# A change to a kernel

A Trainium2 kernel in raw Bass. Each change is traced through the code before it is run; then its result is given, and at the end why.

## The inputs

From the reference program:

~~~python
D_MODEL = 1024
BATCH = 1
SEQ = 512
DEPTH = 1
GRID_W = 64
CTX_LEN = 256
MIX_WIDTH = D_MODEL
FOURIER_HEAD_DIM = 64
FOURIER_WIDTH = MIX_WIDTH // 4
FOURIER_HEADS = FOURIER_WIDTH // FOURIER_HEAD_DIM
SSD_WIDTH = MIX_WIDTH - FOURIER_WIDTH
SSD_HEAD_DIM = 64
SSD_HEADS = SSD_WIDTH // SSD_HEAD_DIM
SSD_GROUPS = 4
SSD_STATE = 128
GROUP_STATE = SSD_GROUPS * SSD_STATE
CONV_WIDTH = 3
CHUNK = 128
D_FF = 2816
N_MOD = 9
MACARON_WEIGHT = 0.5
EPS = 1e-6
CONV_DIM = GROUP_STATE + SSD_WIDTH + GROUP_STATE
PROJ_WIDTH = FOURIER_WIDTH + SSD_WIDTH + CONV_DIM + 2 * SSD_HEADS
DEPTH_2 = 2
HEAD_DIM = 64
BLOCK = 128
ROPE_THETA = 10000.0
FOX_HEADS = 8
DSA_HEADS = 8
IDX_HEADS = 4
IDX_DIM = 64
DSA_TOPK_MAX = 256
RET_HEADS = 8
SWA_Q_HEADS = 8
SWA_KV_HEADS = 2
SWA_WINDOW = 128
N_BRANCH = 4
BRANCH_WIDTH = 8 * HEAD_DIM
N_IN = sum(COL_SIZES)
_drawn_inputs = setup_inputs
def setup_inputs(seed=0):
    out = dict(first_inputs(seed))
    for name, value in second_inputs(seed + 1).items():
        if name != "x":
            out[name + "_2"] = value
    return out
def setup_inputs(seed=0):
    import zlib
    import numpy as np
    out = dict(_drawn_inputs(seed))
    spreads = {}
    factors = {'conv_b': 2.938,
     'd_skip': 3.075,
     'forget_bias_2': 40.416,
     'ret_norm_2': 6.945,
     'attn_sinks_2': 97.107,
     'ffn_norm_2': 3.054,
     'conv_b_2': 5.849,
     'final_norm_2': 21.71}
    for name, (base, spread) in spreads.items():
        noise = np.random.default_rng([zlib.crc32(name.encode()), seed]).standard_normal(out[name].shape)
        drawn = base * np.exp(spread * noise) if base else spread * noise
        out[name] = jnp.asarray(drawn.astype(out[name].dtype))
    for name, factor in factors.items():
        out[name] = (out[name] * factor).astype(out[name].dtype)
    return out
~~~

## The kernel

This version passes the check below. Parts that the changes do not touch are left out, as marked.

~~~python
from contextlib import ExitStack
import numpy as np
import concourse.bass as bass
from concourse import mybir
F32 = mybir.dt.float32
F32R = mybir.dt.float32r
ALU = mybir.AluOpType
ACT = mybir.ActivationFunctionType
AX = mybir.AxisListType
D = 1024
L = 512
LC = 256
FF = 2816
NH = 12
# ... lines 15 to 17 left out
Z0, C0, XS0, B0, DT0 = 256, 1024, 1536, 2304, 2816
QA, KA, VA, FA, QB, KB, VB, QI, KI, WI, QC, KC, VC, GC, QD, KD, VD, GT = (
    0, 512, 1024, 1536, 1544, 2056, 2120, 2184, 2440, 2504, 2508, 3020, 3532, 4044, 4556, 5068, 5196, 5324)
def plan():
    s = []
    def fm(key, pieces):
        s.append((key, tuple(pieces), 0, 8, sum(p[3] for p in pieces)))
    def cols(key, name, i, at, n):
        for c in range(0, n, 128):
            fm(key, [(name, i, at + c, 128)])
    def tm(key, pieces):
        n = sum(p[3] for p in pieces)
        if 8 * n <= CAP:
            s.append((key, tuple(pieces), 0, 8, n))
        else:
            s.append((key, tuple(pieces), 0, 4, n))
            s.append((key, tuple(pieces), 4, 4, n))
    def ffn(n, g_name, g_at, u_name, u_at, d_name, i):
        for g in range(2):
            for j in range(11 * g, 11 * g + 11):
                fm(n, [(g_name, i, g_at + 128 * j, 128)])
                fm(n, [(u_name, i, u_at + 128 * j, 128)])
            for m in range(8):
                s.append((n, ((d_name, i, 128 * m, 128),), 11 * g, 6, 128))
                s.append((n, ((d_name, i, 128 * m, 128),), 11 * g + 6, 5, 128))
# ... lines 43 to 53 stand in the diff
        w2 = "w_in_2"
        def branch(n):
            if n == 0:
                cols("gt", w2, l, GT, 1024)
                after_first()
            for m in range(0, 8, 2):
                if n > 0:
                    cols("gt", w2, l, GT + 1024 * n + 128 * m, 256)
                s.append(("br", (("w_branch_2", (l, n), 128 * m, 256),), 0, 4, 256))
        def after_first():
            cols("qd", w2, l, QD, 512)
            cols("kc", w2, l, KC, 512)
            tm("vc", [(w2, l, VC, 256)])
            tm("vc", [(w2, l, VC + 256, 256)])
        cols("qi", w2, l, QI, 256)
        fm("kbi", [(w2, l, KI, 64), (w2, l, KI, 64)])
        fm("kbi", [(w2, l, KB, 64), (w2, l, KB, 64)])
        tm("vbwf", [(w2, l, VB, 64), (w2, l, WI, 4), (w2, l, FA, 8)])
# ... lines 72 to 88 left out
def offsets(stream):
    at, where, out = 0, {}, []
    for _, pieces, k0, nk, nc_ in stream:
# ... lines 92 to 110 left out
CAT = {}
_n = 0
for _k, _w in CON:
    CAT[_k] = _n
# ... lines 115 to 154 left out
class Eng:
# ... lines 156 to 162 left out
    def do(self, fn, after=(), inc=True):
        self.wait(after)
        if not inc:
            fn(self.e)
            return None
        self.n += 1
        fn(self.e).then_inc(self.sem, 1)
        return (self.sem, self.n)
    def now(self):
        return (self.sem, self.n)
# ... lines 173 to 191 left out
class Ring:
    def __init__(self, aps):
        self.slots, self.i = [Slot(a) for a in aps], 0
    def take(self):
        for _ in self.slots:
            s = self.slots[self.i % len(self.slots)]
            self.i += 1
            if not s.out:
                s.out = True
                return s
        raise AssertionError("all slots of a ring are held")
def chain(*gens):
    for g in gens:
        yield from g
def program(nc, WS, AW, XT, CT, FW, PR, CN, OUT):
    STREAM = plan()
    OFF, _ = offsets(STREAM)
    ctx = ExitStack()
    names = [0]
    def sbuf(stack, shape, dt=F32):
        names[0] += 1
        return stack.enter_context(nc.sbuf_tensor(f"b{names[0]}", shape, dt))
    with ctx:
        def sem(n):
            return ctx.enter_context(nc.semaphore(n))
        P = Eng(nc.tensor, sem("s_pe"))
        A = Eng(nc.scalar, sem("s_act"))
        V = Eng(nc.vector, sem("s_dve"))
        G = Eng(nc.gpsimd, sem("s_pool"))
        S = Eng(nc.sync, sem("s_sp"))
# ... lines 222 to 226 left out
        def pool(fn, after):
            return G.do(fn, [after, G.now()])
        def dma(eng, out, in_, after=()):
            k = didx[0] % ND
            didx[0] += 1
            eng.wait([after, (dsem[k], dcount[k])] if dcount[k] else after)
            dcount[k] += 16
            eng.e.dma_start(out, in_).then_inc(dsem[k], 16)
            return (dsem[k], dcount[k])
# ... lines 236 to 239 left out
        HH = sbuf(ctx, [128, 8, L], F32R)
        HL = sbuf(ctx, [128, 8, L], F32R)
# ... lines 242 to 249 left out
        T = Ring([sbuf(ctx, [128, 512]) for _ in range(5)])
        TB = Ring([sbuf(ctx, [128, 512]) for _ in range(5)])
        PSt = [ctx.enter_context(nc.psum_tensor(f"ps{i}", [128, 512], F32)) for i in range(8)]
        PS = Ring(PSt[0:6])
        PY = Ring(PSt[6:8])
        def pv(name, i=0, n=1):
            return par[:, PAT[name] + i:PAT[name] + i + n]
        st = {"dma": 0, "split": 0, "use": 0}
        raw_tok, raw_free, split_tok, split_free = {}, [[] for _ in range(NR)], {}, [[] for _ in range(NS)]
        def pump_dma(limit):
            while st["dma"] < min(limit, len(STREAM)):
                c = st["dma"]
                _, _, _, nk, n = STREAM[c]
                k = c % NR
                S.wait(raw_free[k])
# ... lines 265 to 268 left out
        def pump_split(limit):
            while st["split"] < min(limit, len(STREAM)):
                c = st["split"]
                _, _, _, nk, n = STREAM[c]
# ... lines 273 to 283 left out
        def next_w(key):
# ... lines 285 to 287 left out
            _, _, k0, nk, n = STREAM[c]
# ... lines 289 to 297 left out
        def barrier():
            t = [e.now() for e in (P, A, V, G) if e.n] + [(dsem[k], dcount[k]) for k in range(ND) if dcount[k]]
            for e in (P, A, V, G):
                e.wait(t)
            return t
        bg = {"gen": None, "rate": 0.0, "due": 0.0}
        def tick(us):
            gen = bg["gen"]
            if gen is None:
                return
            bg["due"] += us * bg["rate"]
            while bg["due"] >= 1.0:
                bg["due"] -= 1.0
# ... lines 311 to 322 stand in the diff
            t = None
            for k in ks:
                a = after(k)
                for n, (u, v) in enumerate(((0, 0), (0, 1), (1, 0))):
                    begin, end = first and k == ks[0] and n == 0, k == ks[-1] and n == 2
                    t = P.do(lambda e: e.matmul(ps, lhs(k)[u], rhs(k)[v], start=begin, stop=last and end),
                             [a, ps_free if begin else None], inc=end)
                if k != ks[-1]:
                    tick(3 * ps.shape[-1] / 2400.0)
            tick(3 * ps.shape[-1] / 2400.0)
            return t
        def fm_tile(key, nk, src, rdy, N):
            b, k = PS.take(), 0
            while k < nk:
                w = next_w(key)
                t = mm3(b[:, 0:N], b.free, lambda i: (w.hi[:, i - k, :], w.lo[:, i - k, :]), src,
                        list(range(k, k + w.nk)), lambda i: [w.tok, rdy[i]], k == 0, k + w.nk == nk)
# ... lines 340 to 342 left out
        def lin_fm(key, count, src, rdy, N, evac, nk=8):
            for m in range(count):
                b, t = fm_tile(key, nk, src, rdy, N)
                evac(m, b, t)
                yield
        def lin_tm(key, count, src, rdy, nb, evac):
            for c in range(count):
                banks, k = [PS.take() for _ in range(nb)], 0
                while k < 8:
                    w = next_w(key)
                    for tb in range(nb):
                        b = banks[tb]
                        t = mm3(b[:, 0:w.n], b.free,
                                lambda i: tuple(x[:, 128 * tb:128 * tb + 128] for x in src(i)),
                                lambda i: (w.hi[:, i - k, :], w.lo[:, i - k, :]), list(range(k, k + w.nk)),
                                lambda i: [w.tok, rdy[i]], k == 0, k + w.nk == 8)
                        if tb == nb - 1:
                            done_w(w, t)
                        if k + w.nk == 8:
                            evac(c, tb, b, t)
                    k += w.nk
                yield
        def split(hi, lo, x, after, scale=1.0):
            a = A.do(lambda e: e.activation(hi, x, ACT.Copy, scale=scale), after)
            v = V.do(lambda e: e.scalar_tensor_tensor(lo, x, scale, hi.bitcast(F32), ALU.mult, ALU.subtract)
                     if scale != 1.0 else e.tensor_tensor(lo, x, hi.bitcast(F32), ALU.subtract), [after, a])
            return [a, v]
# ... lines 370 to 372 left out
        class Norm:
            def __init__(self, N, n=8):
                self.b, self.N, self.n, self.i, self.held = PY.take(), N, n, 0, None
            def add(self, tile, tok):
# ... lines 377 to 380 left out
            def flush(self):
                if self.held is None:
                    return
                q, a = self.held
                self.held = None
                i = self.i
                self.i += 1
                self.p = P.do(lambda e: e.matmul(self.b[:, 0:self.N], ones, q[:, 0:self.N], start=(i == 0),
                                                 stop=(i == self.n - 1)), [a, c_tok, self.b.free if i == 0 else None])
                q.free = [self.p]
# ... lines 391 to 396 left out
        def prenorm(tiles, toks, N, gain, shift, free, out, HH, HL):
# ... lines 398 to 402 left out
            for i in range(8):
# ... lines 404 to 408 left out
                else:
                    a = A.do(lambda e: e.activation(HH[:, i, 0:N], q[:, 0:N], ACT.Identity, bias=shift(i)),
                             [v, free, m_tok])
                    v2 = V.do(lambda e: e.scalar_tensor_tensor(
# ... lines 413 to 419 left out
        def addnorm(dst, dtoks, tiles, toks, N, gain, nr, out):
            r, t = nr.finish()
            for i in range(8):
# ... lines 423 to 425 left out
                v2 = V.do(lambda e: e.tensor_tensor(dst[i], dst[i], q[:, 0:N], ALU.add), [v, dtoks[i]])
# ... lines 427 to 431 left out
        def src_of(hi, lo, N):
            return lambda k: (hi[:, k, 0:N], lo[:, k, 0:N])
        hsrc = src_of(HH, HL, L)
# ... lines 435 to 444 left out
        def ada(ring, blocks):
            pend, todo = [], [(n, kp) for n in blocks for kp in range(4)]
            def load():
                if todo:
                    n, kp = todo.pop(0)
                    s = ring.take()
                    pend.append((n, kp, s, dma(S, s[:, :], AW[4 * n + kp], s.free)))
            for _ in range(len(ring.slots)):
                load()
            while pend:
                n, kp, s, tk = pend.pop(0)
# ... lines 456 to 487 left out
        def shift(idx, which):
            return lambda i: mod[:, 8 * idx + i, which:which + 1]
        def gain(i):
            return lambda t: gn[:, i, t:t + 1]
        def parg(name, at=0):
            return lambda t: pv(name, at + t)
        def ffn(key, ph, Y, ytok, src, rdy, N, conv=None, norm=None):
            hh = sbuf(ph, [128, 11, N], F32R)
            hl = sbuf(ph, [128, 11, N], F32R)
            for g in range(2):
                hr = []
                for j in range(11):
# ... lines 500 to 510 left out
                    else:
# ... lines 512 to 521 left out
                        v1 = taps(bg, tg, q, jj)
# ... lines 523 to 525 left out
                        v2 = taps(b, t, h, jj + 22)
# ... lines 527 to 544 left out
        def softplus(x, tmp, after):
            ab, u, w, d = tmp
            v = V.do(lambda e: e.tensor_scalar(ab, x, -1.0, None, ALU.mult), after)
            v = V.do(lambda e: e.tensor_tensor(ab, ab, x, ALU.min), [v])
            a = A.do(lambda e: e.activation(u, ab, ACT.Exp), [v])
            v = V.do(lambda e: e.tensor_scalar(w, u, 1.0, None, ALU.add), [a])
            a = A.do(lambda e: e.activation(ab, w, ACT.Ln), [v])
            v = V.do(lambda e: e.tensor_scalar(d, w, -1.0, 1e-30, ALU.add, ALU.max), [v])
            v = V.do(lambda e: e.reciprocal(w, d), [v, a])
            v = V.do(lambda e: e.tensor_tensor(ab, ab, w, ALU.mult), [v, a])
            v = V.do(lambda e: e.tensor_tensor(ab, ab, u, ALU.mult), [v])
            v = V.do(lambda e: e.scalar_tensor_tensor(d, u, -0.5, u, ALU.mult, ALU.mult), [v])
            v = V.do(lambda e: e.tensor_tensor(d, d, u, ALU.add), [v])
            v = V.do(lambda e: e.tensor_tensor(d, d, ab, ALU.max), [v])
            return V.do(lambda e: e.scalar_tensor_tensor(x, x, 0.0, d, ALU.max, ALU.add), [v])
        def conv_silu(out, b, t, ch, N, after):
            w0, w1, w2 = (pv("conv_w", 14 * r + ch) for r in range(3))
            o = T.take()
            a = A.do(lambda e: e.activation(o[:, 0:N], b[:, 0:N], ACT.Identity, bias=pv("conv_b", ch), scale=w1),
                     [t, o.free])
            v = V.do(lambda e: e.scalar_tensor_tensor(o[:, 1:N], b[:, 0:N - 1], w0, o[:, 1:N], ALU.mult, ALU.add), [a])
            v = V.do(lambda e: e.scalar_tensor_tensor(o[:, 0:N - 1], b[:, 1:N], w2, o[:, 0:N - 1], ALU.mult, ALU.add),
                     [v])
            b.free = [v]
            a = A.do(lambda e: e.activation(out, o[:, 0:N], ACT.Silu), [v, after])
            o.free = [a]
            return a
        def turn(dst, src, nb, after):
            b = PS.take()
            for i in range(nb):
                p = P.do(lambda e: e.transpose(b[:, 128 * i:128 * i + 128], src[:, 128 * i:128 * i + 128], ident),
                         [after, b.free if i == 0 else None, c_tok], inc=(i == nb - 1))
            a = A.do(lambda e: e.activation(dst, b[:, 0:128 * nb].rearrange("p (i n) -> p i n", i=nb), ACT.Copy), [p])
            b.free = [a]
            return a, p
        def upto(strip, j, lo, n, ofs=0):
            at = 385 + lo - 128 * j + ofs
            return strip[:, at:at + n]
        pump_dma(NR)
        x = tiles_of(X)
        with ExitStack() as ph:
# ... lines 586 to 590 left out
            barrier()
        cstk = ExitStack()
        CX = sbuf(cstk, [128, 8, LC])
        HC = sbuf(cstk, [128, 8, LC], F32R)
        LW = sbuf(cstk, [128, 8, LC], F32R)
        dcx = dma(A, CX[:, :, :], CT.rearrange("p (t n) -> p t n", t=8))
        cx = tiles_of(CX)
        rdyc = []
        ystk = ExitStack()
        yx, ytx = sbuf(ystk, [128, 8, L]), [None] * 8
        with ExitStack() as ph:
            ring = Ring([sbuf(ph, [128, 1024]) for _ in range(2)])
            nx = Norm(L)
            def side():
                yield from prenorm(cx, [dcx] * 8, LC, gain(6), shift(0, 1), [], rdyc, HC, LW)
                yield from ada(ring, range(4, 18))
# ... lines 607 to 612 left out
            barrier()
        toks, rdy = [], []
        with ExitStack() as ph:
            yc, ytc = sbuf(ph, [128, 8, LC]), [None] * 8
            hold = {}
            def side():
                yield from addnorm(x, [d2] * 8, tiles_of(yx), ytx, L, gain(1), nx, toks)
                yield from prenorm(x, toks, L, gain(2), shift(3, 0), [P.now()], rdy, HH, HL)
                hold["n"] = Norm(LC)
            class Late:
                def add(self, tile, tok):
                    hold["n"].add(tile, tok)
            run(ffn("ffn1c", ph, yc, ytc, src_of(HC, LW, LC), rdyc, LC, norm=Late()), side(), 0.3)
            toks_c = []
            run(addnorm(cx, [dcx] * 8, tiles_of(yc), ytc, LC, gain(7), hold["n"], toks_c))
            barrier()
        ystk.close()
        mx = ExitStack()
        h0 = sbuf(mx, [128, 2, 4, 192])
        nalog = sbuf(mx, [128, 24])
        dt = sbuf(mx, [128, 4, 24])
# ... lines 634 to 646 stand in the diff
        with ExitStack() as ph:
            strips = sbuf(ph, [128, 1800])
            cdt = sbuf(ph, [128, 2, 24])
            cda = sbuf(ph, [128, 2, 24])
            wg = sbuf(ph, [128, 2, 24])
            tmp = sbuf(ph, [128, 4, 4, 24])
            xw = sbuf(ph, [128, 2, 2, 192])
# ... lines 654 to 756 stand in the diff
                a = conv_silu(o[:, 0:LC], b, t, 4 + m, LC, o.free)
                dst = xt[:, :, 128 * m:128 * m + 128] if m < 6 else bt[:, :, 128 * (m - 6):128 * (m - 6) + 128]
                a2, p = turn(dst, o, 2, a)
                o.free = [p]
                tt.append(a2)
            def csums():
                v = softplus(cdt[:, :, :], [tmp[:, i, 0:2, :] for i in range(4)], cdts)
                for i in range(2):
                    v = V.do(lambda e: e.tensor_tensor(cda[:, i, :], cdt[:, i, :], nalog[:, :], ALU.mult), [v])
                yield
                for i in range(2):
                    for d, (strip, js, o) in enumerate(((sb_, range(i, 2), 1), (sf, range(0, i + 1), -1))):
                        js = list(js)
                        b = PS.take()
                        for j in js:
                            p = P.do(lambda e: e.matmul(b[:, 0:12], upto(strip, j, 128 * i, 128, o),
                                                        cda[:, j, 12 * d:12 * d + 12],
                                                        start=(j == js[0]), stop=(j == js[-1])),
                                     [v, b.free if j == js[0] else None])
                        a = A.do(lambda e: e.activation(wg[:, i, 12 * d:12 * d + 12], b[:, 0:12], ACT.Exp), [p])
# ... lines 777 to 784 stand in the diff
                    for i in range(2):
                        for r in range(3):
                            h = 3 * g + r
                            v = V.do(lambda e: e.tensor_scalar(
                                xw[:, d, i, 64 * r:64 * r + 64], xt[:, i, 64 * h:64 * h + 64],
                                wg[:, i, 12 * d + h:12 * d + h + 1], None, ALU.mult), [sums_tok["w"], tt, pfree[d]])
                    b = PS.take()
                    for i in range(2):
                        p = P.do(lambda e: e.matmul(b[:, 0:192], bt[:, i, 128 * g:128 * g + 128], xw[:, d, i, :],
                                                    start=(i == 0), stop=(i == 1)), [v, tt, b.free if i == 0 else None])
                    pfree[d] = [p]
# ... lines 796 to 818 stand in the diff
        def group(g):
            gt_[g] = []
            for i in range(4):
                b = PS.take()
                p = P.do(lambda e: e.matmul(b[:, :], bT[:, g, 128 * i:128 * i + 128], cT[:, g, :],
                                            start=True, stop=True), [btt[g], ct[g], b.free])
                a = A.do(lambda e: e.activation(gg[:, i, :], b[:, :], ACT.Copy), [p, gfree[0]])
                b.free = [a]
                gt_[g].append(a)
        def head(h):
            g, r, hp = h // 3, h % 3, h % 2
            if hp == 0:
                ybs[h // 2] = PY.take()
            yb = ybs[h // 2]
            art = []
            for d in range(2):
                b = PS.take()
                for n, part in enumerate((arh, arl)):
                    p = P.do(lambda e: e.matmul(b[:, :], idr[0:12, h:h + 1].to_broadcast([12, 128]), part[:, d, :],
                                                start=(n == 0), stop=(n == 1)),
                             [sums_tok["row", d], i_tok, b.free if n == 0 else None], inc=n == 1)
                a = A.do(lambda e: e.activation(ar[:, hp, d, :], b[:, :], ACT.Copy), [p, arfree[hp]])
                b.free = [a]
# ... lines 842 to 848 stand in the diff
            state["art", h] = art
        def u1(h, i):
            hp, hf, hb = h % 2, h, 12 + h
            lo, hi = 128 * i, 128 * i + 128
            q, dg = TB.take(), TB.take()
            art = state["art", h]
            V.do(lambda e: e.scalar_tensor_tensor(dg[:, 0:128], ar[:, hp, 0, lo:hi], acol[:, i, hf:hf + 1], mf,
                                                  ALU.subtract, ALU.add), [art, act_, dm, dg.free])
            v = V.do(lambda e: e.scalar_tensor_tensor(dg[:, 128:256], ar[:, hp, 1, lo:hi], acol[:, i, hb:hb + 1], mb,
                                                      ALU.subtract, ALU.add))
            al = None
            if i > 0:
                al = A.do(lambda e: e.activation(q[:, 0:lo], ar[:, hp, 1, 0:lo], ACT.Exp, bias=nacol[:, i, hb:hb + 1]),
                          [art, act_, q.free])
            if i < 3:
                al = A.do(lambda e: e.activation(q[:, hi:512], ar[:, hp, 0, hi:512], ACT.Exp,
                                                 bias=nacol[:, i, hf:hf + 1]), [art, act_, q.free])
# ... lines 866 to 868 left out
        def u2(h, i):
# ... lines 870 to 872 left out
            m_ = T.take()
            v = V.do(lambda e: e.tensor_scalar(dg[:, 0:128], dg[:, 256:384], dt[:, i, hf:hf + 1], None, ALU.mult), [a])
            if i > 0:
                V.do(lambda e: e.scalar_tensor_tensor(m_[:, 0:lo], q[:, 0:lo], dt[:, i, hb:hb + 1], gg[:, i, 0:lo],
                                                      ALU.mult, ALU.mult), [al, m_.free, gt_[h // 3]])
            v = V.do(lambda e: e.scalar_tensor_tensor(dg[:, 0:128], dg[:, 384:512], dt[:, i, hb:hb + 1], dg[:, 0:128],
                                                      ALU.mult, ALU.add), [v])
            if i < 3:
                w = V.do(lambda e: e.scalar_tensor_tensor(m_[:, hi:512], q[:, hi:512], dt[:, i, hf:hf + 1],
                                                          gg[:, i, hi:512], ALU.mult, ALU.mult),
                         [al, m_.free, gt_[h // 3]])
            v = V.do(lambda e: e.tensor_tensor(dg[:, 0:128], dg[:, 0:128], gg[:, i, lo:hi], ALU.mult),
                     [v, gt_[h // 3]])
            v = V.do(lambda e: e.scalar_tensor_tensor(m_[:, lo:hi], ident, pv("dskip", h), dg[:, 0:128],
                                                      ALU.mult, ALU.add), [v, m_.free])
            q.free = dg.free = [v]
            gfree[0] = [v]
            state[h, i] = (m_, v)
        def u3(h, i):
# ... lines 892 to 922 stand in the diff
                q = TB.take()
                a = A.do(lambda e: e.activation(q[:, :], sz[:, 3 * hf_ + i, :], ACT.Square),
                         [ztoks[3 * hf_ + i], q.free])
                sq.append((q, a))
            done = []
            for o, seq in enumerate([[(0, 0, 128, 0, 128, True, False), (1, 0, 64, 0, 128, False, True)],
                                     [(0, 0, 128, 0, 64, True, False), (1, 0, 64, 0, 64, False, True),
                                      (2, 0, 128, 64, 128, True, False), (1, 64, 128, 64, 128, False, True)],
                                     [(1, 64, 128, 0, 128, True, False), (2, 0, 128, 0, 128, False, True)]]):
                b = PS.take()
# ... lines 933 to 935 left out
                done.append(p)
                q2 = T.take()
# ... lines 938 to 946 left out
        barrier()
        mx.close()
        cstk.close()
        with ExitStack() as ph:
# ... lines 951 to 961 left out
            barrier()
        with ExitStack() as ph:
# ... lines 964 to 970 left out
            barrier()
        for l in range(2):
            with ExitStack() as ph:
                cs = sbuf(ph, [128, 1024])
# ... lines 975 to 985 left out
                nFh, nFl = yh[0:8, 0, :], yl[0:8, 0, :]
                wi = sbuf(ph, [128, 4, 4])
                stat = sbuf(ph, [128, 32, 5])
                cos, sin = cs[:, 0:512], cs[:, 512:1024]
                cm, band = cmb[:, 0:512], cmb[:, 512:768]
                dc = [dma(A, cs[:, :], CN[:, CAT["cos"]:CAT["cos"] + 1024]),
                      dma(A, cmb[:, :], CN[:, CAT["cm"]:CAT["cm"] + 768]),
# ... lines 993 to 1009 stand in the diff
                        toks_[m] = A.do(lambda e: e.activation(dst[:, m, :], b[:, :], ACT.Copy), [t])
                        b.free = [toks_[m]]
                    return ev
                def keep_tm(dst, toks_, w, free=None):
                    def ev(c, tb, b, t):
                        a = A.do(lambda e: e.activation(dst[:, tb, 256 * c:256 * c + w], b[:, 0:w], ACT.Copy),
                                 [t, free])
                        b.free = [a]
                        toks_.append(a)
                    return ev
                def heads(qT, kT, vt, q_tok, k_tok, v_tok, kof, vof, mask, spans, yt, yfree, extra=None, sink=None):
                    units = [(t, j, p_) for t in range(4) for j in range(4) for p_ in range(2)]
                    state, banks = {}, {}
                    def s1(u):
                        t, j, p_ = units[u]
# ... lines 1025 to 1027 left out
                        rows = slice(64 * p_, 64 * p_ + 64)
# ... lines 1029 to 1032 left out
                        if extra is not None:
                            for k, row in enumerate((nFh, nFl)):
                                p = P.do(lambda e: e.matmul(b[:, 0:n], idr[0:8, h:h + 1].to_broadcast([8, 128]),
                                                            row[:, lo:hi], start=False, stop=(k == 1)), [extra],
                                         inc=k == 1)
# ... lines 1038 to 1071 left out
                    def s3(u):
# ... lines 1073 to 1077 left out
                        yb = banks[t]
# ... lines 1079 to 1099 left out
                def select(j):
                    n = 128 * (j + 1)
                    sc = T.take()
                    for h in range(4):
                        rows = slice(64 * (h % 2), 64 * (h % 2) + 64)
# ... lines 1105 to 1134 left out
                def retention(yt, yfree, D0, D1):
                    units = [(h, i) for h in range(8) for i in range(4)]
                    state, banks, dhs = {}, {}, {}
                    ring = Ring([D0, D1])
                    def c1(u):
# ... lines 1140 to 1144 left out
                        rows = slice(64 * (h % 2), 64 * (h % 2) + 64)
# ... lines 1146 to 1151 left out
                        s, tk = dhs[h]
# ... lines 1153 to 1158 left out
                    def c2(u):
# ... lines 1160 to 1163 left out
                        yb = banks[h // 2]
# ... lines 1165 to 1169 left out
                    def norm(t):
                        yb, p = banks[t], state["p"]
# ... lines 1172 to 1245 left out
                strip = flat_mg[:, 0:900]
                lf = flat_mg[:, 1024:1056].rearrange("p (a b) -> p a b", a=4)
                tmp = flat_mg[:, 1056:1184].rearrange("p (i a b) -> p i a b", i=4, a=4)
# ... lines 1249 to 1323 left out
                barrier()
            with ExitStack() as ph:
                Y, yt = sbuf(ph, [128, 8, L]), [None] * 8
                run(ffn("ffnb", ph, Y, yt, hsrc, rdy, L, conv=l))
                toks = [V.do(lambda e: e.tensor_tensor(x[i], x[i], Y[:, i, :], ALU.add), [yt[i], toks[i]])
# ... lines 1329 to 1332 left out
                barrier()
# ... lines 1334 to 1338 left out
        for i in range(8):
# ... lines 1340 to 1342 left out
            tk = dma(S, OUT[:, 512 * i:512 * i + 512], q[:, :], [v])
            q.free = [tk]
            ot.append(tk)
        S.wait(ot)
        assert st["use"] == len(STREAM)
def kernel(**inputs):
# ... lines 1349 to 1353 left out
    def cols(v, n):
        return v.reshape(n, 128).T
# ... lines 1356 to 1362 left out
    for (_, pieces, k0, nk, n), at in zip(stream, off):
        if at in done:
            continue
        done.add(at)
        dst = ws[at:at + 128 * nk * n].reshape(128, nk, n)
# ... lines 1368 to 1398 left out
~~~

## The check

Each version is built for the chip and then run in the instruction-level simulator with its race detector on. The run must end, and the outputs must be finite and agree with the reference within bounds. A version can fail by a data race, a semaphore race, a deadlock, NaN or inf, wrong values, a read of memory that it has not written, or a refusal by the build. The simulator fills memory that was never written with NaN and refuses most reads of bytes that still belong to an earlier tile.

## Change 1, to the kernel above

~~~diff
--- before.py
+++ after.py
@@ -43,11 +43,11 @@
     ffn("ffn1", "ffn1_w_gate", 0, "ffn1_w_up", 0, "ffn1_w_down", 0)
     ffn("ffn1c", "ffn1_w_gate", 0, "ffn1_w_up", 0, "ffn1_w_down", 0)
     tm("dt", [("w_in", 0, DT0, 24)])
-    tm("uf", [("w_in", 0, 0, 256)])
-    cols("z", "w_in", 0, Z0, 768)
+    cols("xbc", "w_in", 0, C0, 1792)
     tm("cdt", [("w_in", 0, DT0, 24)])
     cols("cxb", "w_in", 0, XS0, 1280)
-    cols("xbc", "w_in", 0, C0, 1792)
+    cols("z", "w_in", 0, Z0, 768)
+    tm("uf", [("w_in", 0, 0, 256)])
     cols("wo", "w_out", 0, 0, 1024)
     ffn("ffn2", "ffn2_w_gate", 0, "ffn2_w_up", 0, "ffn2_w_down", 0)
     for l in range(2):
@@ -311,12 +311,17 @@
                 bg["gen"] = None
                 next(gen, None)
                 bg["gen"] = gen
+        pending = []
+        def flush():
+            while pending:
+                pending.pop(0)()
         def run(fore, back=(), rate=0.0):
             back = iter(back)
             bg.update(gen=back, rate=rate, due=0.0)
             for _ in fore:
                 pass
             bg["gen"] = None
+            flush()
             for _ in back:
                 pass
         def mm3(ps, ps_free, lhs, rhs, ks, after, first=True, last=True):
@@ -634,13 +639,27 @@
         da = sbuf(mx, [128, 4, 24])
         acol = sbuf(mx, [128, 4, 24])
         nacol = sbuf(mx, [128, 4, 24])
-        arh = sbuf(mx, [12, 2, L], F32R)
-        arl = sbuf(mx, [12, 2, L], F32R)
+        arow = sbuf(mx, [12, 2, L])
         masks = sbuf(mx, [128, 256])
         sz = sbuf(mx, [128, 6, L])
-        fm = sbuf(mx, [128, 2, L])
+        dd = sbuf(mx, [128, 256])
+        fw = sbuf(mx, [128, 2, 128])
         a = A.do(lambda e: e.activation(nalog[:, :], pv("alog", 0, 24), ACT.Exp), [d0])
         na_tok = V.do(lambda e: e.tensor_scalar(nalog[:, :], nalog[:, :], -1.0, None, ALU.mult), [a])
+        cT = sbuf(mx, [128, 4, L])
+        bT = sbuf(mx, [128, 4, L])
+        xtx = sbuf(mx, [128, 4, 768])
+        ct, xtt, btt = [None] * 4, [None] * 6, [None] * 4
+        def ev_x(m, b, t):
+            if m < 4:
+                ct[m] = conv_silu(cT[:, m, :], b, t, m, L, None)
+            elif m < 10:
+                o = T.take()
+                a = conv_silu(o[:, :], b, t, m, L, o.free)
+                xtt[m - 4], p = turn(xtx[:, :, 128 * (m - 4):128 * (m - 4) + 128], o, 4, a)
+                o.free = [p]
+            else:
+                btt[m - 10] = conv_silu(bT[:, m - 10, :], b, t, m, L, None)
         dm = dma(A, masks[:, :], CN[:, CAT["mf"]:CAT["mf"] + 256])
         mf, mb = masks[:, 0:128], masks[:, 128:256]
         zt = [None] * 6
@@ -654,103 +673,53 @@
             strips_t = dma(A, strips[:, :], CN[:, CAT["sf"]:CAT["sf"] + 1800])
             ds = [strips_t]
             sf, sb_ = strips[:, 0:900], strips[:, 900:1800]
-            with ExitStack() as p2:
-                tab = sbuf(p2, [128, 4096])
-                dd = sbuf(p2, [128, 256])
-                uf = sbuf(p2, [128, 4, 256])
-                fw = sbuf(p2, [128, 2, 128])
-                pcs = sbuf(p2, [128, 2, 512])
-                arow = sbuf(p2, [12, 2, L])
-                dtab = [dma(A, tab[:, :], CN[:, CAT["cl"]:CAT["cl"] + 4096]),
-                        dma(A, dd[:, :], CN[:, CAT["dc"]:CAT["dc"] + 256])]
-                z = V.do(lambda e: e.memset(fw[:, :, :], 0.0))
-                dfw = [dma(A, fw[64 * (h % 2):64 * (h % 2) + 64, h // 2, 64 * (h % 2):64 * (h % 2) + 64], FW[h], [z])
-                       for h in range(4)]
-                def fourier():
-                    pfree = [None, None]
-                    for m in range(2):
-                        pt = []
-                        for cs in range(2):
-                            b = PS.take()
-                            for i in range(4):
-                                p = P.do(lambda e: e.matmul(
-                                    b[:, :], uf[:, i, 128 * m:128 * m + 128],
-                                    tab[:, 2048 * cs + 512 * i:2048 * cs + 512 * i + 512],
-                                    start=(i == 0), stop=(i == 3)), [ut, dtab, b.free if i == 0 else None], inc=i == 3)
-                            a = A.do(lambda e: e.activation(pcs[:, cs, :], b[:, :], ACT.Copy), [p, pfree[cs]])
-                            b.free = [a]
-                            pt.append(a)
-                            yield
+            ddd = [dma(A, dd[:, :], CN[:, CAT["dc"]:CAT["dc"] + 256])]
+            z = V.do(lambda e: e.memset(fw[:, :, :], 0.0))
+            dfw = [dma(A, fw[64 * (h % 2):64 * (h % 2) + 64, h // 2, 64 * (h % 2):64 * (h % 2) + 64], FW[h], [z])
+                   for h in range(4)]
+            def ev_dt(dst, out):
+                def ev(c, tb, b, t):
+                    v = V.do(lambda e: e.tensor_tensor(dst[:, tb, :], b[:, 0:24], pv("dtb", 0, 24), ALU.add), [t])
+                    b.free = [v]
+                    out.append(v)
+                return ev
+            def sums():
+                v = softplus(dt[:, :, :], [tmp[:, i, :, :] for i in range(4)], dts)
+                for i in range(4):
+                    v = V.do(lambda e: e.tensor_tensor(da[:, i, :], dt[:, i, :], nalog[:, :], ALU.mult),
+                             [v, na_tok])
+                sums_tok["dt"] = v
+                yield
+                for i in range(4):
+                    for d, (strip, js) in enumerate(((sf, range(0, i + 1)), (sb_, range(i, 4)))):
+                        js = list(js)
                         b = PS.take()
-                        for cs in range(2):
-                            p = P.do(lambda e: e.matmul(b[:, :], dd[:, 128 * cs:128 * cs + 128], pcs[:, cs, :],
-                                                        start=(cs == 0), stop=(cs == 1)),
-                                     [pt, b.free if cs == 0 else None])
-                            pfree[cs] = [p]
-                        q = T.take()
-                        a = A.do(lambda e: e.activation(q[:, :], b[:, :], ACT.Copy), [p, q.free])
-                        b.free = [a]
-                        yield
-                        b = PS.take()
-                        p = P.do(lambda e: e.matmul(b[:, :], fw[:, m, :], q[:, :], start=True, stop=True),
-                                 [a, dfw, b.free])
-                        q.free = [p]
-                        fmt.append(A.do(lambda e: e.activation(fm[:, m, :], b[:, :], ACT.Copy), [p]))
-                        b.free = [fmt[-1]]
-                        yield
-                def ev_dt(dst, out):
-                    def ev(c, tb, b, t):
-                        v = V.do(lambda e: e.tensor_tensor(dst[:, tb, :], b[:, 0:24], pv("dtb", 0, 24), ALU.add), [t])
-                        b.free = [v]
-                        out.append(v)
-                    return ev
-                def ev_uf(c, tb, b, t):
-                    a = A.do(lambda e: e.activation(uf[:, tb, :], b[:, 0:256], ACT.Copy), [t])
-                    b.free = [a]
-                    ut.append(a)
-                def ev_z(m, b, t):
-                    zt[m] = A.do(lambda e: e.activation(sz[:, m, :], b[:, :], ACT.Silu), [t])
-                    b.free = [zt[m]]
-                def sums():
-                    v = softplus(dt[:, :, :], [tmp[:, i, :, :] for i in range(4)], dts)
-                    for i in range(4):
-                        v = V.do(lambda e: e.tensor_tensor(da[:, i, :], dt[:, i, :], nalog[:, :], ALU.mult),
-                                 [v, na_tok])
-                    sums_tok["dt"] = v
+                        for j in js:
+                            p = P.do(lambda e: e.matmul(
+                                b[:, 0:12], upto(strip, j, 128 * i, 128), da[:, j, 12 * d:12 * d + 12],
+                                start=(j == js[0]), stop=(j == js[-1])),
+                                [v, ds, b.free if j == js[0] else None])
+                        v1 = V.do(lambda e: e.tensor_copy(acol[:, i, 12 * d:12 * d + 12], b[:, 0:12]), [p])
+                        v2 = V.do(lambda e: e.tensor_scalar(nacol[:, i, 12 * d:12 * d + 12], b[:, 0:12], -1.0, None,
+                                                            ALU.mult), [p])
+                        b.free = [v1, v2]
                     yield
-                    for i in range(4):
-                        for d, (strip, js) in enumerate(((sf, range(0, i + 1)), (sb_, range(i, 4)))):
-                            js = list(js)
-                            b = PS.take()
-                            for j in js:
-                                p = P.do(lambda e: e.matmul(
-                                    b[:, 0:12], upto(strip, j, 128 * i, 128), da[:, j, 12 * d:12 * d + 12],
-                                    start=(j == js[0]), stop=(j == js[-1])),
-                                    [v, ds, b.free if j == js[0] else None])
-                            v1 = V.do(lambda e: e.tensor_copy(acol[:, i, 12 * d:12 * d + 12], b[:, 0:12]), [p])
-                            v2 = V.do(lambda e: e.tensor_scalar(nacol[:, i, 12 * d:12 * d + 12], b[:, 0:12], -1.0, None,
-                                                                ALU.mult), [p])
-                            b.free = [v1, v2]
-                        yield
-                    sums_tok["col"] = [v1, v2]
-                    for d, strip in enumerate((sf, sb_)):
-                        b = PS.take()
-                        for j in range(4):
-                            p = P.do(lambda e: e.matmul(b[0:12, :], da[:, j, 12 * d:12 * d + 12],
-                                                        upto(strip, j, 0, 512), start=(j == 0), stop=(j == 3)),
-                                     [ds, b.free if j == 0 else None])
-                        r = V.do(lambda e: e.tensor_copy(arow[:, d, :], b[0:12, :]), [p])
-                        b.free = [r]
-                        sums_tok["row", d] = split(arh[:, d, :], arl[:, d, :], arow[:, d, :], [r])
-                        yield
-                ut, fmt, dts, sums_tok = [], [], [], {}
-                rdyc = []
-                run(chain(lin_tm("dt", 1, hsrc, rdy, 4, ev_dt(dt, dts)), lin_tm("uf", 1, hsrc, rdy, 4, ev_uf)),
-                    prenorm(cx, toks_c, LC, gain(8), shift(3, 1), [P.now()], rdyc, HC, LW), 3.0)
-                run(lin_fm("z", 6, hsrc, rdy, L, ev_z), chain(sums(), fourier()), 2.5)
-                barrier()
-            xt = sbuf(ph, [128, 2, 768])
-            bt = sbuf(ph, [128, 2, 512])
+                sums_tok["col"] = [v1, v2]
+                for d, strip in enumerate((sf, sb_)):
+                    b = PS.take()
+                    for j in range(4):
+                        p = P.do(lambda e: e.matmul(b[0:12, :], da[:, j, 12 * d:12 * d + 12],
+                                                    upto(strip, j, 0, 512), start=(j == 0), stop=(j == 3)),
+                                 [ds, b.free if j == 0 else None])
+                    r = V.do(lambda e: e.tensor_copy(arow[:, d, :], b[0:12, :]), [p])
+                    b.free = [r]
+                    rows.append(r)
+                    yield
+            dts, sums_tok, rdyc, rows = [], {}, [], []
+            run(lin_tm("dt", 1, hsrc, rdy, 4, ev_dt(dt, dts)))
+            szf = sz[:, :, :].rearrange("p a b -> p (a b)")
+            xt = szf[:, 0:1536].rearrange("p (a b) -> p a b", a=2)
+            bt = szf[:, 1536:2560].rearrange("p (a b) -> p a b", a=2)
             tt, cdts = [], []
             def ev_c(m, b, t):
                 o = T.take()
@@ -777,8 +746,12 @@
                         b.free = [a]
                         yield
                 sums_tok["w"] = V.do(lambda e: e.tensor_tensor(wg[:, :, :], wg[:, :, :], cdt[:, :, :], ALU.mult), [a])
+            def side():
+                yield from prenorm(cx, toks_c, LC, gain(8), shift(3, 1), [P.now()], rdyc, HC, LW)
+                yield from sums()
+            run(lin_fm("xbc", 14, hsrc, rdy, L, ev_x), side(), 0.5)
             run(lin_tm("cdt", 1, src_of(HC, LW, LC), rdyc, 2, ev_dt(cdt, cdts)))
-            run(lin_fm("cxb", 10, src_of(HC, LW, LC), rdyc, LC, ev_c), csums(), 1.0)
+            run(lin_fm("cxb", 10, src_of(HC, LW, LC), rdyc, LC, ev_c), csums(), 0.5)
             pfree = [None, None]
             for g in range(4):
                 for d in range(2):
@@ -796,23 +769,64 @@
                     h0t = A.do(lambda e: e.activation(h0[:, d, g, :], b[:, 0:192], ACT.Copy), [p])
                     b.free = [h0t]
             barrier()
-        cT = sbuf(mx, [128, 4, L])
-        bT = sbuf(mx, [128, 4, L])
-        xt = sbuf(mx, [128, 4, 768])
+        arh, arl = (t[0:12, :, :].rearrange("p (d a) n -> p d (a n)", d=2)[:, :, 0:L] for t in (HC, LW))
+        for d in range(2):
+            sums_tok["row", d] = split(arh[:, d, :], arl[:, d, :], arow[:, d, :], rows)
         gg = CX[:, :, :].rearrange("p (a b) n -> p a (b n)", b=2)
         ar = sbuf(mx, [128, 2, 2, L])
-        ct, xtt, btt = [None] * 4, [None] * 6, [None] * 4
-        def ev_x(m, b, t):
-            if m < 4:
-                ct[m] = conv_silu(cT[:, m, :], b, t, m, L, None)
-            elif m < 10:
-                o = T.take()
-                a = conv_silu(o[:, :], b, t, m, L, o.free)
-                xtt[m - 4], p = turn(xt[:, :, 128 * (m - 4):128 * (m - 4) + 128], o, 4, a)
-                o.free = [p]
-            else:
-                btt[m - 10] = conv_silu(bT[:, m - 10, :], b, t, m, L, None)
-        run(lin_fm("xbc", 14, hsrc, rdy, L, ev_x))
+        uf = sbuf(mx, [128, 4, 256])
+        tabs = Ring([sbuf(mx, [128, 512]) for _ in range(3)])
+        ut, rdy8 = [], [None] * 8
+        def fourier():
+            todo, held = [(m, cs, i) for m in range(2) for cs in range(2) for i in range(4)], []
+            def load():
+                if todo:
+                    _, cs, i = todo.pop(0)
+                    s, at = tabs.take(), CAT[("cl", "sl")[cs]] + 512 * i
+                    held.append((s, dma(S, s[:, :], CN[:, at:at + 512], s.free)))
+            for _ in range(3):
+                load()
+            for m in range(2):
+                pc, pt = [T.take(), T.take()], []
+                for cs in range(2):
+                    b = PS.take()
+                    for i in range(4):
+                        s, tk = held.pop(0)
+                        p = P.do(lambda e: e.matmul(b[:, :], uf[:, i, 128 * m:128 * m + 128], s[:, :],
+                                                    start=(i == 0), stop=(i == 3)),
+                                 [ut, tk, b.free if i == 0 else None])
+                        s.free = [p]
+                        load()
+                        if i < 3:
+                            tick(0.86)
+                    a = A.do(lambda e: e.activation(pc[cs][:, :], b[:, :], ACT.Copy), [p, pc[cs].free])
+                    b.free = [a]
+                    pt.append(a)
+                    tick(0.86)
+                b = PS.take()
+                for cs in range(2):
+                    p = P.do(lambda e: e.matmul(b[:, :], dd[:, 128 * cs:128 * cs + 128], pc[cs][:, :],
+                                                start=(cs == 0), stop=(cs == 1)),
+                             [pt, ddd, b.free if cs == 0 else None])
+                pc[1].free = [p]
+                q = pc[0]
+                a = A.do(lambda e: e.activation(q[:, :], b[:, :], ACT.Copy), [p])
+                b.free = [a]
+                tick(1.7)
+                b = PS.take()
+                p = P.do(lambda e: e.matmul(b[:, :], fw[:, m, :], q[:, :], start=True, stop=True), [a, dfw, b.free])
+                q.free = [p]
+                rdy8[m] = split(HH[:, m, :], HL[:, m, :], b[:, :], [p])
+                b.free = rdy8[m]
+                tick(0.86)
+                yield
+        def ev_uf(c, tb, b, t):
+            a = A.do(lambda e: e.activation(uf[:, tb, :], b[:, 0:256], ACT.Copy), [t])
+            b.free = [a]
+            ut.append(a)
+        def ev_z(m, b, t):
+            zt[m] = A.do(lambda e: e.activation(sz[:, m, :], b[:, :], ACT.Silu), [t])
+            b.free = [zt[m]]
         vd, act_ = sums_tok["dt"], sums_tok["col"]
         state, arfree, gt_, ztoks, ybs = {}, [[None, None], [None, None]], {}, [None] * 6, {}
         gfree = [None]
@@ -842,7 +856,7 @@
                 art.append(a)
                 q = T.take()
                 a = A.do(lambda e: e.activation(q[:, :], ar[:, hp, d, :], ACT.Exp), [a, q.free])
-                v = V.do(lambda e: e.tensor_tensor(q[:, :], q[:, :], cT[:, g, :], ALU.mult), [a, ct[g]])
+                v = pool(lambda e: e.tensor_tensor(q[:, :], q[:, :], cT[:, g, :], ALU.mult), [a, ct[g]])
                 p = P.do(lambda e: e.matmul(yb[64 * hp:64 * hp + 64, :], h0[:, d, g, 64 * r:64 * r + 64], q[:, :],
                                             start=(d == 0), stop=False), [v, h0t, yb.free if d == 0 else None])
                 q.free = [p]
@@ -892,31 +906,38 @@
             hp = h % 2
             yb = ybs[h // 2]
             m_, v = state.pop((h, i))
-            p = P.do(lambda e: e.matmul(yb[64 * hp:64 * hp + 64, :], xt[:, i, 64 * h:64 * h + 64], m_[:, :],
+            p = P.do(lambda e: e.matmul(yb[64 * hp:64 * hp + 64, :], xtx[:, i, 64 * h:64 * h + 64], m_[:, :],
                                         start=False, stop=(i == 3)), [v, xtt[h // 2]])
             m_.free = [p]
             if hp == 1 and i == 3:
                 t = h // 2
+                assert zt[t] is not None
                 ztoks[t] = V.do(lambda e: e.tensor_tensor(sz[:, t, :], sz[:, t, :], yb[:, :], ALU.mult), [p, zt[t]])
                 yb.free = [ztoks[t]]
         units = [(h, i) for h in range(NH) for i in range(4)]
-        group(0)
-        head(0)
-        for k in range(len(units) + 2):
-            if 0 <= k - 2 < len(units):
-                u3(*units[k - 2])
-            if 0 <= k - 1 < len(units):
-                u2(*units[k - 1])
-                h, i = units[k - 1]
-                if i == 3 and h % 3 == 2 and h < NH - 1:
-                    group(h // 3 + 1)
-            if k < len(units):
-                u1(*units[k])
-                if units[k][1] == 1 and units[k][0] + 1 < NH:
+        def ssd():
+            group(0)
+            head(0)
+            yield
+            for k in range(len(units) + 2):
+                if k < len(units):
+                    u1(*units[k])
+                    yield
+                if 0 <= k - 2:
+                    u3(*units[k - 2])
+                    yield
+                if 0 <= k - 1 < len(units):
+                    u2(*units[k - 1])
+                    yield
+                    h, i = units[k - 1]
+                    if i == 3 and h % 3 == 2 and h < NH - 1:
+                        group(h // 3 + 1)
+                        yield
+                if k < len(units) and units[k][1] == 1 and units[k][0] + 1 < NH:
                     head(units[k][0] + 1)
-        rdy = [None] * 8
-        for m in range(2):
-            rdy[m] = split(HH[:, m, :], HL[:, m, :], fm[:, m, :], [fmt, P.now()])
+                    yield
+        run(chain(lin_fm("z", 6, hsrc, rdy, L, ev_z), lin_tm("uf", 1, hsrc, rdy, 4, ev_uf), fourier()), ssd(), 2.0)
+        rdy = rdy8
         for hf_ in range(2):
             sq = []
             for i in range(3):
@@ -993,17 +1014,20 @@
                       dma(A, blk[:, :], CN[:, CAT["blk"]:CAT["blk"] + 128])]
                 def rope(dst, toks_, free=None):
                     def ev(m, b, t):
-                        q, r = T.take(), T.take()
+                        flush()
+                        q = T.take()
                         a = A.do(lambda e: e.activation(q[:, :], b[:, :], ACT.Copy), [t, q.free])
-                        b.free = [a]
                         for k in range(4):
                             o, i = 32 * k, 32 * (k ^ 1)
-                            g = pool(lambda e: e.tensor_tensor(r[o:o + 32, :], q[i:i + 32, :], sin[i:i + 32, :],
-                                                               ALU.mult), [a, r.free, dc])
-                        v = V.do(lambda e: e.tensor_tensor(q[:, :], q[:, :], cos, ALU.mult), [a, dc, g])
-                        v3 = V.do(lambda e: e.tensor_tensor(dst[:, m, :], r[:, :], q[:, :], ALU.add), [v, g, free])
-                        q.free = r.free = [v3]
-                        toks_[m] = v3
+                            v = V.do(lambda e: e.tensor_tensor(dst[o:o + 32, m, :], b[i:i + 32, :], sin[i:i + 32, :],
+                                                               ALU.mult), [t, dc, free])
+                        b.free = [a, v]
+                        g = pool(lambda e: e.tensor_tensor(q[:, :], q[:, :], cos, ALU.mult), [a, dc])
+                        def last():
+                            toks_[m] = V.do(lambda e: e.tensor_tensor(dst[:, m, :], dst[:, m, :], q[:, :], ALU.add),
+                                            [v, g])
+                            q.free = [toks_[m]]
+                        pending.append(last)
                     return ev
                 def keep(dst, toks_):
                     def ev(m, b, t):
~~~

### Trace

1. Hunks in order.
 - `plan`: stream order becomes dt, xbc, cdt, cxb, z, uf.
 - `run`: gains `pending` and `flush()`, which runs between the foreground and the drain of `back`.
 - `mx` buffers: arh, arl and fm go; arow, dd, fw, cT, bT and xtx arrive; `ev_x` moves up.
 - `ph` phase: p2, tab and pcs go; `xt`/`bt` become views of sz; `sums` fills `rows`.
 - Runs: xbc is paired with prenorm plus sums, csums gets rate 0.5.
 - After the phase: arh/arl become views of HC/LW; uf and a 3-slot ring `tabs` are allocated; `fourier` streams its table and splits into HH/HL.
 - `head`: the cT product moves to GpSimd. `u3` reads xtx. The SSD loop becomes generator `ssd()` behind z, uf and fourier.
 - `rope`: the rotated half is computed by VectorE from PSUM into `dst`, the cosine product on GpSimd, the sum deferred.

2. Stream order against use. The runs call "dt", "xbc", "cdt", "cxb", then `chain(lin_fm("z"...), lin_tm("uf"...), fourier())`. This equals the new plan order, and the following key "wo" is unchanged. Closed.

3. Space, since cT, bT and xtx now live during `ph`. Of the buffers the diff moves, the old peak was arh+arl+fm 12 KiB plus p2 (tab 16, dd 1, uf 4, fw 1, pcs 4, arow 4 = 30), so 42 KiB beside ph's other buffers. The new figure is arow 4, dd 1, fw 1, cT 8, bT 8, xtx 12 = 34 KiB. After `ph`, the new set is 34 plus ar 8, uf 4, tabs 6 = 52 KiB. The old peak with strips 7200, cdt/cda/wg 576, tmp 1536 and xw 3072 bytes was 42 KiB + 12384 = 55392 bytes, against 53248 now. Closed.

4. Do the views fit and are they free? sz has 6·512 = 3072 columns per partition; xt takes 0:1536 and bt 1536:2560. The z evacuation that overwrites them is emitted only after `barrier()`, and A is among the waiting engines. For HC, `"p (d a) n -> p d (a n)"` with d=2 gives [12, 2, 1024], cut to 512; LW is the same shape and both are F32R. Their last readers are the cxb matmuls before the barrier. `split(..., rows)` waits for both arow copies. Closed.

5. Are tokens filled when read? `sums` starts inside side() after the whole dt run, so `dts` has four entries. `rdyc` is complete because `run` drains side before cdt. `csums` starts after cdt. `ut` is filled before fourier's body starts, since chain reaches it last. `sums_tok["row", d]` is set before ssd. Closed.

6. Could ssd overtake z, tripping `assert zt[t] is not None`? One z tile is 8 ticks of 3·512/2400 = 0.64 µs at rate 2.0, about 10.2 steps. A pair of heads needs about 8 units times 3 steps plus two heads, about 26. Pair 0 ends after roughly 28 steps, when z tiles 0 and 1 exist; pair 5 needs about 160, while z ends at 61. Closed.

7. Ring holding under the new order u1(k), u3(k-2), u2(k-1). TB: u1(k) takes two while (k-1) still holds two, so 4 of 5. T: m_(k-2) is freed before u2(k-1) takes another, so one; fourier holds pc[0] and pc[1], and head takes one briefly: 4 of 5. PS: uf holds four and a background group or head takes one at a time: 5 of 6. PY: head(2t+2) is called at k = 8t+5, while pair t-1 was freed at u3 in k = 8t+1; two slots suffice. Closed.

8. Fourier trips. Loads 0, 1, 2 fill the three slots. Trip 0 pops a slot, the matmul yields p, `s.free = [p]`, and load 3 waits for p on the SP queue. A middle trip repeats this; the last three find `todo` empty. Every wait is on an instruction emitted earlier, so no cycle forms with the weight DMAs on SP. A chunk's sum is start i==0, stop i==3; background matmuls use other banks, so their starts do not clear these bits. `pc[0]` is overwritten only after [p], the last matmul reading it. Closed.

9. Does the first tabs DMA on SP respect old memory? `barrier` makes P, A, V, G wait, not S. By step 3, ar takes the first 8192 bytes of ph's area and uf the next 4096, so tabs begins about at 12288, where ph ended at 12384. Of ph's buffers, only the tail of xw can be touched. fourier's first load is emitted after z and uf; SP by then has issued later weight DMAs with `S.wait(raw_free[k])`. Which splits those cover depends on NR and NS, which are left out. With six z chunks plus uf passed since the barrier, an unordered pair would need a deep ring. Not shown to fail.

10. HH is overwritten by fourier while uf has read it. The split waits p, a PE instruction issued after all z and uf matmuls; the Trainium skill's TensorE page says matmuls complete in program order. No ssd step reads HH. Later HH writes follow the sq matmuls on PE, though their split lines are left out. Closed.

11. GpSimd in `head`: q and cT are both SBUF. The producer a and ct[g] are waited, and PE waits v from `pool`. No PSUM operand. Closed.

12. `rope`, operands. `b[i:i+32]` is PSUM and `sin[i:i+32]` SBUF, so one PSUM input and one SBUF input; output starts at quadrant o. The VectorE page restricts two SBUF inputs in different quadrants, which does not occur. The values equal the old `r[o] = q[i]*sin[i]`. The `free` wait guards the write to dst; the final add waits [v, g], and v is the last of four increments on V. b is released with [a, v], q only by `last`. Closed.

13. `rope`, same bank: A reads b into q after t, and V reads b after the same t. Nothing orders them. The PSUM page says reads against reads on one bank and quadrant by ScalarE and VectorE collide on silicon. Does the check count it? No write is involved, so as a data race the pair is harmless; whether the simulator's conflict test includes two reads cannot be settled from the code. This stays open as the main risk.

14. `rope`, deferral: could a consumer read `toks_[m]` as None? Each next rope evacuation flushes the previous one, and `run` flushes before draining `back`. A background consumer inside the same run, or a foreground consumer chained after rope, would see None. Those runs lie in left-out lines, so no failure is shown.

15. Weighing. Space, stream order, aliases, rings and the zt assertion close. Open points are the two reads of one PSUM bank in step 13, the deferred token in step 14 and SP's ordering in step 9. None is certain from the printed lines. The riskiest new access is the VectorE read of `b` in rope; its reuse is closed by `b.free = [a, v]`. A pass is forecast, with a bank conflict as the likeliest miss.

Verdict before the run: it passes the check (chance of passing: 64 in 100).

### Result

The version failed with a data race.

~~~text
PsumBankConflict: PSUM bank conflict (core 0): DVE READ(ps0) and the earlier Activation READ(ps0) both use PSUM bank 0, partitions 32-63, and nothing orders them: the earlier instruction is Activation instruction #930 and engine DVE is only synchronized with Activation instructions through #924.
Prior Instruction I-13765 : ACT Activation wait:S[s_pe]>=667 out=[dt.float32@b24_set:[[512, 128], [1, 512]]] in=[dt.float32@ps0_set:[[512, 128], [1, 512]], 0, 1, 0] func=ActivationFunctionType.Copy  update:S[s_act]++1
Current Instruction I-13770 : DVE TensorTensor wait:S[s_d5]>=144 out=[dt.float32@b90_set:[[2048, 32], [1, 512]]] in=[dt.float32@ps0_set+16384:[[512, 32], [1, 512]], dt.float32@b82_set+33280:[[1024, 32], [1, 512]]] op=AluOpType.mult  update:S[s_dve]++1
~~~

## Trying a fix

Step 13 left this open. ACT #930 copies `b` (ps0); the DVE product at +16384 = 32·512 is trip k=0, reading partitions 32-63, with DVE synchronized only through #924. The repair must make the four products wait on `a`; only `rope` prints this unordered pair.

~~~diff
--- before.py
+++ after.py
@@ -1021,5 +1021,5 @@
                             o, i = 32 * k, 32 * (k ^ 1)
                             v = V.do(lambda e: e.tensor_tensor(dst[o:o + 32, m, :], b[i:i + 32, :], sin[i:i + 32, :],
-                                                               ALU.mult), [t, dc, free])
+                                                               ALU.mult), [t, a, dc, free])
                         b.free = [a, v]
                         g = pool(lambda e: e.tensor_tensor(q[:, :], q[:, :], cos, ALU.mult), [a, dc])
~~~

`a` is emitted before the four VectorE products and depends on none of them, so the wait orders both reads of the bank and closes no cycle. `b.free = [a, v]` still guards reuse, and no buffer grows. What remains is step 14: a consumer in a left-out run could take `toks_[m]` while it is still None, which could show as a race. The fault closes; a hidden second one is the risk. Chance of passing: 77 in 100.

The patched version passed the check.

The run confirms that a wait on `a` orders the two readers, and the patch cures the fault; the patched version was not run on a chip. It gives up the overlap of the ScalarE copy with the VectorE products and keeps the rest of the change. No run shows a consumer meeting an unset `toks_[m]`, the risk the forecast named. The try says that the repair must make the products wait on `a`. That is too strict, since making the ScalarE copy wait for the last of the four products would also order the two reads.

## Why change 1 failed

The Trainium skill's PSUM page decides the case: two engines on one bank and one 32-partition quadrant need an order between them, and reads against reads count. The matmul's token `t` orders each reader after the write, not one reader against the other. Before the change GpSimd formed the products from `q` in SBUF, so ScalarE alone read `b`.

A chip could return wrong data where the two reads overlap: the page measures ScalarE-read with VectorE-read raising `PSUM_COLLISION` on 20 of 20 executes, with mostly wrong data for colliding readers.

The trace in hindsight. Step 13 found the exact pair and then misjudged it: "No write is involved, so as a data race the pair is harmless". It had just cited the PSUM page, which counts reads against reads as collisions and as wrong data. The check as printed does not say whether its race detector counts two reads; the run shows that it does. With the page's rule already cited, calling the pair harmless, and step 15 then forecasting a pass, was the error. Step 12 is right that `b.free = [a, v]` protects the bank from its next user, and step 15 repeats it; that line does not order the two readers with each other. Step 8 calls `p` the last matmul that reads `pc[0]`, but that matmul reads `pc[1]`. The wait still covers `pc[0]`, because the matmul that reads it is issued earlier and matmuls complete in program order.

Step 9 left the tabs overlap open, and step 14 the deferred token. The patch touches neither, and the patched version passed with both as the change wrote them.

To carry over. When a change moves an operand from an SBUF copy to the PSUM bank that another engine is copying, check that the two reads are ordered with each other wherever they touch the same 32-partition quadrant; a shared wait on the matmul does not order them, and two reads collide too.
